# A change to a kernel

A Trainium2 kernel in raw Bass. Each change is traced through the code before it is run; then its result is given, and at the end why.

## The inputs

From the reference program:

~~~python
D_MODEL = 2048
BATCH = 1
SEQ = 512
DEPTH = 1
DEC_BATCH = 8
DEC_SEQ = 1
PAST_LEN = 4096
PAGE_SIZE = 128
MIX_WIDTH = D_MODEL
ATTN_WIDTH = MIX_WIDTH // 2
GMLP_WIDTH = MIX_WIDTH - ATTN_WIDTH
N_HEADS = 8
HEAD_DIM = ATTN_WIDTH // (2 * N_HEADS)
QK_DIM = 2 * HEAD_DIM
V_DIM = ATTN_WIDTH // N_HEADS
N_GROUPS = 8
GROUP_DIM = GMLP_WIDTH // N_GROUPS
CHUNK = 128
D_FF = 4 * D_MODEL
PLE_DIM = 256
Q_BLOCK = 128
IN_WIDTH = 3 * ATTN_WIDTH + 2 * GMLP_WIDTH
RMS_EPS = 1e-6
NEG_INF = -1e30
kernel_name = "hymba_diffattn_gmlp_decode_step"
_drawn_inputs = setup_inputs
def setup_inputs(seed: int = 0) -> dict:
    key = jax.random.key(seed)
    ks = jax.random.split(key, 32)
    n_pages = PAST_LEN // PAGE_SIZE
    n_used = DEC_BATCH * n_pages
    n_pool = n_used + max(1, n_used // 4)
    perm = jax.random.permutation(ks[0], n_pool)
    page_table = perm[:n_used].reshape(DEC_BATCH, n_pages).astype(jnp.int32)
    def nrm(k, shape, s):
        return jax.random.normal(k, shape, jnp.float32) * s
    def gain(k, shape):
        return 1.0 + 0.05 * jax.random.normal(k, shape, jnp.float32)
    return {
        "x_prompt": nrm(ks[1], (BATCH, SEQ, D_MODEL), 1.0),
        "x_sample": nrm(ks[2], (DEC_BATCH, DEC_SEQ, D_MODEL), 1.0),
        "cache_k": nrm(ks[3], (DEPTH, n_pool, PAGE_SIZE, N_HEADS, QK_DIM), 1.0),
        "cache_v": nrm(ks[4], (DEPTH, n_pool, PAGE_SIZE, N_HEADS, V_DIM), 1.0),
        "page_table": page_table,
        "p_prompt": nrm(ks[5], (DEPTH, BATCH, SEQ, PLE_DIM), 1.0),
        "p_sample": nrm(ks[6], (DEPTH, DEC_BATCH, DEC_SEQ, PLE_DIM), 1.0),
        "g_mix": gain(ks[7], (DEPTH, D_MODEL)),
        "w_in": nrm(ks[8], (DEPTH, D_MODEL, IN_WIDTH), D_MODEL ** -0.5),
        "lam_q1": nrm(ks[9], (DEPTH, HEAD_DIM), 0.1),
        "lam_k1": nrm(ks[10], (DEPTH, HEAD_DIM), 0.1),
        "lam_q2": nrm(ks[11], (DEPTH, HEAD_DIM), 0.1),
        "lam_k2": nrm(ks[12], (DEPTH, HEAD_DIM), 0.1),
        "g_sub": gain(ks[13], (DEPTH, V_DIM)),
        "g_v": gain(ks[14], (DEPTH, GMLP_WIDTH)),
        "w_s": nrm(ks[15], (DEPTH, N_GROUPS, CHUNK, CHUNK), CHUNK ** -0.5),
        "b_s": 1.0 + nrm(ks[16], (DEPTH, N_GROUPS, CHUNK), 0.1),
        "w_out": nrm(ks[17], (DEPTH, MIX_WIDTH, D_MODEL), MIX_WIDTH ** -0.5),
        "g_ffn": gain(ks[18], (DEPTH, D_MODEL)),
        "w_up": nrm(ks[19], (DEPTH, D_MODEL, D_FF), D_MODEL ** -0.5),
        "w_down": nrm(ks[20], (DEPTH, D_FF, D_MODEL), (1.5 * D_FF) ** -0.5),
        "g_ple": gain(ks[21], (DEPTH, D_MODEL)),
        "w_ple_gate": nrm(ks[22], (DEPTH, D_MODEL, D_MODEL), D_MODEL ** -0.5),
        "w_ple_proj": nrm(ks[23], (DEPTH, PLE_DIM, D_MODEL), PLE_DIM ** -0.5),
        "g_final": gain(ks[24], (D_MODEL,)),
    }
def setup_inputs(seed=0):
    import zlib
    import numpy as np
    out = dict(_drawn_inputs(seed))
    spreads = {}
    factors = {'lam_q1': 29.607, 'lam_k1': 47.893, 'g_ple': 8.0, 'lam_q2': 8.0, 'lam_k2': 8.0}
    for name, (base, spread) in spreads.items():
        noise = np.random.default_rng([zlib.crc32(name.encode()), seed]).standard_normal(out[name].shape)
        drawn = base * np.exp(spread * noise) if base else spread * noise
        out[name] = __import__('jax').numpy.asarray(drawn.astype(out[name].dtype))
    for name, factor in factors.items():
        out[name] = (out[name] * factor).astype(out[name].dtype)
    return out
~~~

## The kernel

This version passes the check below. Parts that the changes do not touch are left out, as marked.

~~~python
from contextlib import ExitStack
import concourse.bass as bass
from concourse import mybir
F32 = mybir.dt.float32
F32R = mybir.dt.float32r
I32 = mybir.dt.int32
ALU = mybir.AluOpType
ACT = mybir.ActivationFunctionType
AX = mybir.AxisListType
RMAX = bass.bass_isa.ReduceOp.max
RADD = bass.bass_isa.ReduceOp.add
ds = bass.ds
P = 128
# ... lines 14 to 17 left out
    def tensor(self, name, shape, dt=F32):
        size = 4
        for d in shape[1:]:
            size *= d
        size = (size + 31) // 32 * 32
        assert self.at + size <= self.end, (name, self.at + size - self.end)
        t = self.nc.alloc_sbuf_tensor_at(name, shape, dt, offset=self.at)
        self.at += size
        return t
# ... lines 27 to 32 left out
def build_layer(nc, x_prompt, x_sample, cache_k, cache_v, page_table, p_prompt, p_sample,
# ... lines 34 to 37 left out
    _, SEQ, D = x_prompt.shape
    NS = x_sample.shape[0]
    T = SEQ + NS
    KT = D // P
    NB = SEQ // P
    _, NPOOL, PAGE, H, QK = cache_k.shape
    HD = QK // 2
    NPG = page_table.shape[1]
    PAST = NPG * PAGE
    AW = H * QK
    G = w_s.shape[1]
# ... lines 49 to 57 left out
    DOWN, O_MAX, SS_OVER = 2.0 ** -20, 2.0 ** 76, 2.0 ** (128 - 40)
# ... lines 59 to 70 left out
    GVS_DONE = 14
    HOT = 2
# ... lines 73 to 92 left out
    with ExitStack() as ctx:
        def sem(name):
            return ctx.enter_context(nc.semaphore(name))
# ... lines 96 to 99 left out
        x_a, h_a, h_b, h_c = xmap.again(), hmap.again(), hmap.again(), hmap.again()
        x_hi = x_a.tensor("x_hi", [P, KT, T], F32R)
        x_lo = x_a.tensor("x_lo", [P, KT, T], F32R)
# ... lines 103 to 110 left out
        KEEP = 2816
        r_a = SbufMap(nc, rmap.at, rmap.end - KEEP)
        r_b = SbufMap(nc, rmap.at, rmap.end - KEEP)
        keep = SbufMap(nc, rmap.end - KEEP, rmap.end)
        ident = top.tensor("ident", [P, P])
        ones = top.tensor("ones", [P, P])
        gains = top.tensor("gains", [P, 4 * KT + G + 1])
        rstd = top.tensor("rstd", [P, T])
        sumsq = top.tensor("sumsq", [P, T])
        t1 = top.tensor("t1", [P, T])
        t2 = top.tensor("t2", [P, T])
        lam = top.tensor("lam", [P, 4])
        eps = top.tensor("eps", [P, 1])
        eps_down = top.tensor("eps_down", [P, 1])
        small = top.tensor("small", [P, 16])
        slope8 = top.tensor("slope8", [P, H])
        cmap = top.sub(2048)
        c_a, c_b = cmap.again(), cmap.again()
        dist = c_a.tensor("dist", [P, SEQ])
        x_blk = c_b.tensor("x_blk", [P, NB, P])
        xs_blk = top.tensor("xs_blk", [NS, P])
        qt = h_b.tensor("qt", [P, H, T])
        kt = h_b.tensor("kt", [P, H, T])
# ... lines 134 to 146 left out
        bias = r_a.tensor("bias", [P, NPG, H])
# ... lines 148 to 166 left out
        gt_s = keep.tensor("gt_s", [P, G, NS])
        gvs = keep.tensor("gvs", [P, G, NS])
# ... lines 169 to 176 left out
        d_old = ra.tensor("d_old", [P, 2, H, NS])
        d_self = ra.tensor("d_self", [P, 2, H, NS])
        kq = ra.tensor("kq", [P, H, NS])
        gnat_at = ra.again()
        vh = ra.tensor("vh", [P, HOT, NB, P])
        gnat = gnat_at.tensor("gnat", [NS, G * P])
        qh = ra.tensor("qh", [P, HOT, SEQ])
        kh = ra.tensor("kh", [P, HOT, SEQ])
        sc = ra.tensor("sc", [P, 2, 2, SEQ])
        pr = ra.tensor("pr", [P, 2, 2, SEQ])
        row_m = ra.tensor("row_m", [P, 2, 2])
        row_n = ra.tensor("row_n", [P, 2, 2])
        row_l = ra.tensor("row_l", [P, 2, 2])
        row_r = ra.tensor("row_r", [P, 2, 2])
# ... lines 191 to 197 stand in the diff
        gsc = g_a.tensor("gsc", [P, HOT, NB, P])
        ul = g_a.tensor("ul", [P, HOT, T])
        wsn = g_a.tensor("wsn", [P, HOT, P])
        wsm = g_a.tensor("wsm", [P, HOT, P])
# ... lines 202 to 209 stand in the diff
        pe_hi = x_b.tensor("pe_hi", [P, PKT, T], F32R)
        pe_lo = x_b.tensor("pe_lo", [P, PKT, T], F32R)
        pe_nat = x_b.tensor("pe_nat", [P, NB, PLE])
# ... lines 213 to 218 left out
        acc = ctx.enter_context(nc.psum_tensor("acc", [P, 2, 1024], F32))
        tp = ctx.enter_context(nc.psum_tensor("tp", [P, 2, 512], F32))
        side = ctx.enter_context(nc.psum_tensor("side", [P, 1024], F32))
# ... lines 222 to 265 left out
        qh_ready, kh_ready = sem("qh_ready"), sem("kh_ready")
        bh_ready = sem("bh_ready")
        s_done = sem("s_done")
        s_left = sem("s_left_psum")
        nmax_ready = sem("nmax_ready")
# ... lines 271 to 276 left out
        pv_done = sem("pv_done")
        ot_ready = sem("ot_ready")
        merge = sem("merge")
        merge_pe = sem("merge_pe")
        merge_act = sem("merge_act")
        merge_pool = sem("merge_pool")
        clamped = sem("clamped")
        sq_ready = sem("sq_ready")
# ... lines 285 to 292 stand in the diff
        group_in = [sem(f"group_in{e}") for e in range(HOT)]
        masked = sem("masked")
        ws_turned = sem("ws_turned")
        wst_ready = sem("wst_ready")
        gsc_ready = sem("gsc_ready")
        mixed = sem("mixed")
        gated_u = sem("gated_u")
# ... lines 300 to 358 left out
        def wait_apart(eng, semaphore, value):
            eng.wait_ge(semaphore, value)
            eng.sem_inc(waited[eng.engine], 1)
        BLOCKS, TURNS = HOT * NB, HOT * NB + HOT
        @block.sync
        def _(sp):
# ... lines 365 to 367 left out
            def page(src, ring, landed, used, number, g):
# ... lines 369 to 522 left out
        def _(act):
# ... lines 524 to 536 left out
            for x in range(X_GROUPS):
# ... lines 538 to 542 left out
                if gg == 3:
                    act.wait_ge(x_in[t % 2], 16 * (t // 2 + 1))
                    act.activation(acc[0:n, :, :].rearrange("p a n -> p (a n)"), x_nat[0:n, t % 2, :], ACT.Square,
                                   accum_out=small[0:n, t:t + 1]).then_inc(x_squared, 1)
# ... lines 547 to 550 left out
            for b, part in enumerate((slice(0, SEQ), slice(SEQ, T))):
                act.wait_ge(tp_done[b], BEFORE[b])
                act.activation(rstd[:, part], tp[:, b, 0:part.stop - part.start], ACT.Sqrt, bias=eps[:, :],
                               scale=1.0 / D).then_inc(tp_free[b], 1)
# ... lines 555 to 562 left out
            def q_over_partitions(i):
                for b in range(2):
# ... lines 565 to 567 left out
                    act.activation(q_all[:, b * 512:(b + 1) * 512], tp[:, b, :], ACT.Copy).then_inc(tp_free[b], 1)
            def values_nat(i):
                act.wait_ge(v_used, 4 + NPG * i + NPG)
                act.activation(o_nat[:, :], side[0:2 * H, :], ACT.Copy).then_inc(o_copied, 1)
            def main(i, first=False):
                for s in range(SLOTS):
# ... lines 574 to 598 left out
                    if s == 3:
                        wait_stored(pair, e)
                        act.activation(kt[:, ds(i, 1), :], k_z[:, :].unsqueeze(1), ACT.Copy).then_inc(kz_copied, 1)
# ... lines 602 to 604 left out
                    if s == 11:
# ... lines 606 to 610 left out
                        act.activation(u_act[:, :], g_act[:, :], ACT.Square).then_inc(g_squared, 1)
# ... lines 612 to 623 left out
            with act.Fori(1, NS) as i:
# ... lines 625 to 627 left out
            act.activation(s_self[:, :, :, :], tp[:, 0, 0:2 * H * NS].rearrange("p (m h s) -> p m h s", m=2, h=H),
                           ACT.Copy, scale=SCALE).then_inc(tp_free[0], 1)
            act.wait_ge(merge, 4)
            act.activation(d_old[:, :, :, :], d_old[:, :, :, :], ACT.Exp).then_inc(merge_act, 1)
            act.activation(d_self[:, :, :, :], d_self[:, :, :, :], ACT.Exp).then_inc(merge_act, 1)
            act.wait_ge(tp_done[1], MERGE[1] + 1)
# ... lines 634 to 639 stand in the diff
            act.wait_ge(merge_act, 3)
            act.dma_start(gs_out, gnat[:, :]).then_inc(out_gs, 16)
# ... lines 642 to 701 stand in the diff
            def squares(i, n):
                wait_apart(act, ss_added, n + 1)
                act.activation(t2[:, :].unsqueeze(1), res[:, ds(i, 1), :], ACT.Square).then_inc(res_sq, 1)
            with act.Fori(0, KT // 2) as i:
# ... lines 706 to 716 left out
            def up(c):
                with act.Fori(0, KT // 2) as j:
                    for e in range(2):
# ... lines 720 to 724 left out
                        act.activation(t2[:, :], t1[:, :], ACT.Square).then_inc(relu_sq, 1)
# ... lines 726 to 743 left out
            for k in range(PKT):
                for b in range(2):
                    n = (0, SEQ) if b == 0 else (SEQ, T)
                    act.wait_ge(tp_done[b], LATE[b] + k + 1)
                    act.activation(pe_hi[:, k, n[0]:n[1]], tp[:, b, 0:n[1] - n[0]], ACT.Copy).then_inc(pe_hi_done, 1)
# ... lines 749 to 753 left out
            def ple(i, first=False, last=False):
                for e in range(2):
# ... lines 756 to 758 left out
                    act.activation(wp_hi[:, :, :], wp_raw[:, e, :, :], ACT.Copy).then_inc(wp_hi_done, 1)
# ... lines 760 to 765 left out
                    act.activation(gated[:, :], t1[:, :], ACT.Sigmoid).then_inc(gate_ready, 1)
# ... lines 767 to 774 left out
            act.activation(small[:, 0:NB], side[:, 0:NB], ACT.Sqrt, bias=eps[:, :], scale=1.0 / D).then_inc(y_norm, 1)
# ... lines 776 to 782 left out
        def _(dve):
            def split_lo(pair, e, p):
                n = 2 * pair + e
                dve.wait_ge(whi_done, PIECES * n + p + 1)
                ks = slice(p * PK, (p + 1) * PK)
                dve.tensor_tensor(w_lo[:, ks, :], w_raw[:, e, ks, :], w_hi[:, ks, :].bitcast(F32), ALU.subtract
# ... lines 789 to 791 left out
            dve.sem_inc(wlo_done, L_CREDIT)
            dve.sem_inc(stored, 2)
            dve.sem_inc(tp_free[0], 1)
# ... lines 795 to 806 stand in the diff
            dve.sem_inc(wp_used, 1)
            dve.sem_inc(proj_left, 1)
            dve.sem_inc(g_summed, 1)
# ... lines 810 to 823 left out
            def x_low(x):
# ... lines 825 to 829 left out
                dve.tensor_tensor(x_lo[:, 4 * gg:4 * gg + 4, to], src, x_hi[:, 4 * gg:4 * gg + 4, to].bitcast(F32),
                                  ALU.subtract).then_inc(x_lo_done, 1)
# ... lines 832 to 879 left out
            def score(i, g):
                n = NPG * i + g
                page = k_page[:, g % 4, :]
# ... lines 883 to 905 left out
            def main(i, first=False):
                for b in range(2):
                    dve.wait_ge(tp_free[b], tp_index(("q", b), b, i - 1) + 2)
                for s in range(SLOTS):
# ... lines 910 to 936 left out
                    if s == 12:
                        dve.wait_ge(g_squared, i + 1)
                        dve.wait_ge(g_summed, i + 1)
                        dve.tensor_tensor(sumsq[:, :], sumsq[:, :], u_act[:, :], ALU.add).then_inc(g_summed, 1)
# ... lines 941 to 943 left out
                dve.wait_ge(k_used, 4 + NPG * i + NPG)
                dve.scalar_tensor_tensor(srow[:, :, :].rearrange("p g (h m) -> p (g h) m", m=2),
                                         s_raw[:, :, :].rearrange("p g (h m) -> p (g h) m", m=2), SCALE,
                                         bias[:, :, :].rearrange("p g h -> p (g h)").unsqueeze(2).broadcast_to(
                                             [P, NPG * H, 2]), ALU.mult, ALU.add).then_inc(scored, 1)
# ... lines 949 to 961 left out
            def mstep(ins):
                nonlocal steps
                steps += 1
                ins.then_inc(merge, 1)
            def after():
                dve.wait_ge(merge, steps)
# ... lines 968 to 973 left out
            for m in range(2):
                ins = dve.tensor_tensor(m_new[:, m, :, :], s_self[:, m, :, :], by_map(m_seq)[:, m, :, :], ALU.max)
            mstep(ins)
            after()
            for m in range(2):
                ins = dve.tensor_tensor(d_old[:, m, :, :], by_map(m_seq)[:, m, :, :], m_new[:, m, :, :], ALU.subtract)
# ... lines 980 to 982 left out
            dve.wait_ge(merge_act, 2)
# ... lines 984 to 997 left out
            mstep(dve.tensor_tensor(gvs[:, :, :], gt_s[:, :, :],
                                    gains[:, 4 * KT:4 * KT + G].unsqueeze(2).broadcast_to([P, G, NS]), ALU.mult))
            after()
            assert steps == GVS_DONE
            mstep(dve.tensor_tensor(gt_s[:, :, :], gvs[:, :, :], w_first[:, :].unsqueeze(2).broadcast_to([P, G, NS]),
                                    ALU.mult))
            after()
            mstep(dve.tensor_tensor(gt_s[:, :, :], gt_s[:, :, :], b_first[:, :].unsqueeze(2).broadcast_to([P, G, NS]),
# ... lines 1006 to 1011 stand in the diff
                ins = dve.tensor_tensor(d_old[:, m, :, :], by_map(o_seq)[:, m, :, :], d_old[:, m, :, :], ALU.mult)
            mstep(ins)
            after()
            mstep(dve.tensor_tensor(d_old[:, :, :, :], d_old[:, :, :, :], s_self[:, :, :, :], ALU.add))
            after()
            mstep(dve.tensor_tensor(d_old[:, :, :, :], d_old[:, :, :, :], m_new[:, :, :, :], ALU.mult))
# ... lines 1018 to 1035 stand in the diff
                    dve.wait_ge(wt_turned, n + 1)
                    dve.wait_ge(p_ready, 2 * n + 2)
                    dve.reciprocal(row_r[:, j % 2, :], row_l[:, j % 2, :]).then_inc(rl_ready, 1)
                    dve.wait_ge(rl_ready, 2 * n + 1)
                    dve.tensor_scalar(row_r[:, j % 2, 1:2], row_r[:, j % 2, 1:2], lam[:, 2:3], None, ALU.mult
                                      ).then_inc(rl_ready, 1)
                    dve.tensor_scalar(wc[:, j % 2, 0:keys], pr[:, j % 2, 0, 0:keys], row_r[:, j % 2, 0:1], None,
                                      ALU.mult).then_inc(w1_ready, 1)
                    dve.wait_ge(w1_ready, n + 1)
# ... lines 1045 to 1061 stand in the diff
                        combine(j - 1)
                    if 2 <= j < 2 + HOT:
                        dve.wait_ge(group_in[j - 2], 64 * i + 64)
# ... lines 1065 to 1118 stand in the diff
                                         a_hi[:, ds(i, 1), :].bitcast(F32), ALU.mult, ALU.subtract
                                         ).then_inc(a_lo_done, 1)
            def add_squares(n):
                dve.wait_ge(res_sq, n + 1)
                dve.wait_ge(ss_added, n + 1)
                dve.tensor_tensor(sumsq[:, :], sumsq[:, :], t2[:, :], ALU.add).then_inc(ss_added, 1)
            dve.memset(sumsq[:, :], 0.0).then_inc(ss_added, 1)
            with dve.Fori(0, KT // 2) as i:
                for e in range(2):
# ... lines 1128 to 1131 left out
                    dve.tensor_copy(res[:, ds(n, 1), :], tokens(acc[:, e, :]).unsqueeze(1)).then_inc(stored, 1)
                    next_input(n, n, KT)
                    add_squares(n)
            def norm(n):
                dve.wait_ge(norm_root, n)
                dve.reciprocal(rstd[:, :], rstd[:, :]).then_inc(norm_ready, 1)
# ... lines 1138 to 1154 left out
            def down(c, last=False):
                with dve.Fori(0, KT // 2) as j:
                    for e in range(2):
# ... lines 1158 to 1162 left out
                        dve.tensor_tensor(res[:, ds(i, 1), :], res[:, ds(i, 1), :], tokens(acc[:, e, :]).unsqueeze(1),
                                          ALU.add).then_inc(stored, 1)
# ... lines 1165 to 1172 left out
            for k in range(PKT):
                for b in range(2):
                    n = (0, SEQ) if b == 0 else (SEQ, T)
                    dve.wait_ge(pe_hi_done, 2 * k + b + 1)
                    dve.tensor_tensor(pe_lo[:, k, n[0]:n[1]], tp[:, b, 0:n[1] - n[0]], pe_hi[:, k, n[0]:n[1]].bitcast(F32),
                                      ALU.subtract).then_inc(tp_free[b], 1)
            norm(2)
            def ys_out(n):
                dve.wait_ge(tp_done[1], LATE[1] + PKT + n + 1)
                dve.tensor_copy(ys_nat[:, ds(n * P, P)], tp[0:NS, 1, 0:P]).then_inc(tp_free[1], 1)
# ... lines 1183 to 1222 left out
        def _(pe):
            def piece(pair, e, p, hi, lo, ready=None, more=False):
# ... lines 1225 to 1228 left out
                for k in range(p * PK, (p + 1) * PK):
                    if ready is not None:
                        ready(k)
                    for w, x in ((w_hi, hi), (w_hi, lo), (w_lo, hi)):
                        for a, b in HALF:
                            first = k == 0 and w is w_hi and x is hi and not more
                            last = k == KT - 1 and w is w_lo
# ... lines 1236 to 1238 left out
            def turn(out, src, n=P):
                return pe.transpose(out, src, ident[0:n, 0:n])
# ... lines 1241 to 1260 left out
            pe.matmul(tp[:, 1, 0:NS], ones[0:NS, :], t2[0:NS, 0:NS], start=True, stop=True).then_inc(tp_done[1], 1)
# ... lines 1262 to 1272 left out
            def weigh(i, g):
                if g == 0:
                    pe.wait_ge(probs_ready, i + 1)
                    pe.wait_ge(values_left, i + 1)
                pe.wait_ge(v_in[g % 4], 16 * (NPG // 4) * i + 16 * (g // 4 + 1))
                for b in range(2):
                    cols = slice(b * 512, (b + 1) * 512)
                    ins = pe.matmul(side[0:2 * H, cols], probs[:, g, :], v_page[:, g % 4, cols],
                                    start=(g == 0), stop=(g == NPG - 1), skip_group_check=True)
                ins.then_inc(v_used, 1)
# ... lines 1283 to 1288 left out
            def turn_unit(i, s):
# ... lines 1290 to 1297 left out
                if s != 13:
                    pe.wait_ge(tp_free[1], tp_index(("samples", s), 1, i) + 1)
                    turn(tp[0:NS, 1, 0:P], src[:, SEQ:T]).then_inc(tp_done[1], 1)
# ... lines 1301 to 1316 left out
            pe.wait_ge(merge, 1)
            pe.wait_ge(merge_pool, 3)
            pe.wait_ge(tp_free[0], MERGE[0] + 1)
            for m in range(2):
                ins = pe.matmul(tp[:, 0, m * H * NS:(m + 1) * H * NS], halves[:, m, :],
                                kq[:, :, :].rearrange("p h s -> p (h s)"), start=True, stop=True)
            ins.then_inc(tp_done[0], 1)
            pe.wait_ge(g_summed, G + 1)
            pe.wait_ge(tp_free[1], MERGE[1] + 1)
            for c in range(NB):
                pe.matmul(tp[:, 1, c:c + 1], sumsq[:, c * P:(c + 1) * P], ones[:, 0:1], start=True, stop=True)
            pe.matmul(tp[:, 1, 8:8 + NS], ones[:, :], sumsq[:, SEQ:T], start=True, stop=True).then_inc(tp_done[1], 1)
            for g in range(NPG):
                weigh(NS - 1, g)
            turn_values(NS - 1)
            pe.wait_ge(merge, GVS_DONE)
            for g in range(G):
# ... lines 1334 to 1346 stand in the diff
                                  kh[half, e, 0:keys], start=True, stop=True).then_inc(s_done, 1)
                def turn_weights(j):
                    n = 2 * NB * i + j
                    pe.wait_ge(wc_ready, n + 1)
                    pe.wait_ge(wt_ready, n + 1)
                    for c in range(j % NB + 1):
                        ins = turn(tp[:, j % 2, c * P:(c + 1) * P], wc[:, j % 2, c * P:(c + 1) * P])
                    ins.then_inc(wt_turned, 1)
                def values(j):
                    n = 2 * NB * i + j
                    e, k = j // NB, j % NB + 1
                    pe.wait_ge(wt_ready, n + 3)
                    pe.wait_ge(ot_ready, n + 1)
# ... lines 1360 to 1370 stand in the diff
                    pe.wait_ge(wst_ready, HOT * i + e + 1)
                    pe.wait_ge(gsc_ready, HOT * i + e + 1)
                    for c in range(NB):
                        ins = pe.matmul(acc[:, e, 512 + c * P:512 + (c + 1) * P], gsc[:, e, c, :], wst[:, e, :],
                                        start=True, stop=True)
                    ins.then_inc(mixed, 1)
                scores(0)
                scores(1)
                for j in range(BLOCKS):
                    if j + 2 < BLOCKS:
                        scores(j + 2)
                    else:
                        turn_spatial(j + 2 - BLOCKS)
                    turn_weights(j)
                    if j >= 1:
                        values(j - 1)
                mix(0)
# ... lines 1388 to 1406 stand in the diff
                    n = 2 * i + e
                    pe.wait_ge(stored, OUT0 + n + 1)
                    pe.wait_ge(xblk_in, 32 * n + 32)
                    for c in range(NB):
                        pe.matmul(acc[:, e, SPLIT + c * P:SPLIT + (c + 1) * P], x_blk[:, c, :], ident[:, :],
                                  start=(c % 2 == 0), stop=False, skip_group_check=True)
                    pe.matmul(acc[:, e, SPLIT + SEQ:SPLIT + T], xs_blk[:, :], ident[0:NS, 0:NS], start=False, stop=False,
                              skip_group_check=True).then_inc(xblk_used, 1)
                    for p in range(PIECES):
                        piece(OUT0 // 2 + i, e, p, x_hi, x_lo, more=True)
# ... lines 1417 to 1439 left out
            for k in range(PKT):
# ... lines 1441 to 1445 left out
                turn(tp[:, 1, 0:NS], pes_nat[:, k * P:(k + 1) * P], NS).then_inc(tp_done[1], 1)
            def turn_result(n):
# ... lines 1448 to 1453 left out
                turn(tp[0:NS, 1, 0:P], hgf[:, SEQ:T]).then_inc(tp_done[1], 1)
# ... lines 1455 to 1510 left out
~~~

## The check

Each version is built for the chip and then run in the instruction-level simulator with its race detector on. The run must end, and the outputs must be finite and agree with the reference within bounds. A version can fail by a data race, a semaphore race, a deadlock, NaN or inf, wrong values, a read of memory that it has not written, or a refusal by the build. The simulator fills memory that was never written with NaN and refuses most reads of bytes that still belong to an earlier tile.

## Change 1, to the kernel above

~~~diff
--- before.py
+++ after.py
@@ -191,7 +191,10 @@
         bh = r_b.tensor("bh", [P, HOT, SEQ])
         wc = r_b.tensor("wc", [P, 2, SEQ])
         wt = r_b.tensor("wt", [P, 2, NB, P])
-        ot = r_b.tensor("ot", [P, H, T])
+        o_tok = r_b.tensor("o_tok", [P, H, NB, P])
+        o_smp = r_b.tensor("o_smp", [P, H, NS])
+        o_sq = r_b.tensor("o_sq", [P, P])
+        ssq = r_b.tensor("ssq", [P, H, NB])
         g_a = SbufMap(nc, xmap.at, xmap.at + H * T * 4)
         g_b = SbufMap(nc, xmap.at + KT * T * 4, xmap.at + (KT + H) * T * 4)
         gn = g_a.tensor("gn", [P, HOT, NB, P])
@@ -202,8 +205,9 @@
         wst = g_a.tensor("wst", [P, HOT, P])
         bb = g_b.tensor("bb", [P, HOT, P])
         sg = g_b.tensor("sg", [P, HOT, T])
-        on = h_c.tensor("on", [P, HOT, T])
-        rr = h_c.tensor("rr", [P, HOT, NB + NS])
+        on = h_c.tensor("on", [P, HOT, NB, P])
+        rp = h_c.tensor("rp", [P, H, NB])
+        rs = h_c.tensor("rs", [P, H, NS])
         x_b = xmap.again()
         y_nat = x_b.tensor("y_nat", [P, NB, D])
         ys_nat = x_b.tensor("ys_nat", [NS, D])
@@ -285,8 +289,7 @@
         ms_done = sem("ms_done")
         ms_left = sem("ms_left_psum")
         rn_ready = sem("rn_ready")
-        dg_ready = sem("dg_ready")
-        spread = sem("spread")
+        on_turned = sem("on_turned")
         on_ready = sem("on_ready")
         attn_hi = sem("attn_hi")
         attn_lo = sem("attn_lo")
@@ -634,6 +637,11 @@
             act.activation(small[:, 0:NB], tp[:, 1, 0:NB], ACT.Sqrt, bias=eps[:, :], scale=1.0 / (G * P))
             act.activation(small[:, 8:8 + NS], tp[:, 1, 8:8 + NS], ACT.Sqrt, bias=eps[:, :],
                            scale=1.0 / (G * P)).then_inc(tp_free[1], 1)
+            def q_head(h, e):
+                act.activation(qh[:, e, :], qt[:, h, 0:SEQ].rearrange("p a n -> p (a n)"), ACT.Copy
+                               ).then_inc(qh_ready, 1)
+            for e in range(HOT):
+                q_head(slice(e, e + 1), e)
             values_nat(NS - 1)
             act.wait_ge(merge_pe, 1)
             act.activation(gnat[:, :], acc[0:NS, 0, :], ACT.Copy).then_inc(merge_act, 1)
@@ -642,60 +650,66 @@
             act.wait_ge(v_used, 4 + NPG * NS)
             for s in (out_k, out_ks, out_v, out_vs, out_g, out_u):
                 act.wait_ge(s, 16 * H)
-            with act.Fori(0, H // HOT) as i:
-                for e in range(HOT):
-                    act.wait_ge(s_left, TURNS * i + 1)
-                    act.activation(qh[:, e, :], qt[:, ds(HOT * i + e, 1), 0:SEQ].rearrange("p a n -> p (a n)"),
-                                   ACT.Copy).then_inc(qh_ready, 1)
+            act.wait_ge(clamped, 1)
+            act.activation(d_self[:, 0, :, :], o_smp[:, :, :], ACT.Square, scale=DOWN).then_inc(sq_ready, 1)
+            def attend(i, last=False):
                 def weights_out(j):
-                    n = 2 * NB * i + j
+                    n = BLOCKS * i + j
                     act.wait_ge(wt_turned, n + 3)
                     act.wait_ge(pv_done, n + 1)
                     k = j % NB + 1
                     act.activation(wt[:, j % 2, 0:k, :], tp[:, j % 2, 0:k * P].rearrange("p (c n) -> p c n", c=k),
                                    ACT.Copy).then_inc(wt_ready, 1)
-                def values_out(j):
-                    n = 2 * NB * i + j
-                    act.wait_ge(pv_done, n + 3)
-                    act.activation(ot[:, ds(HOT * i + j // NB, 1), j % NB * P:(j % NB + 1) * P],
-                                   side[:, (j % 2) * 512:(j % 2) * 512 + P].unsqueeze(1), ACT.Copy
-                                   ).then_inc(ot_ready, 1)
-                for j in range(2 * NB):
-                    n = 2 * NB * i + j
+                def square_sum(j):
+                    h = ds(HOT * i + j // NB, 1)
+                    act.wait_ge(sq_ready, BLOCKS * i + j + 1)
+                    wait_apart(act, ot_ready, BLOCKS * i + j + 3)
+                    act.activation(o_sq[:, :].unsqueeze(1), o_tok[:, h, j % NB, :], ACT.Square, scale=DOWN,
+                                   accum_out=ssq[:, h, j % NB]).then_inc(sq_ready, 1)
+                for j in range(BLOCKS):
                     keys = (j % NB + 1) * P
-                    act.wait_ge(nmax_ready, n + 1)
+                    act.wait_ge(nmax_ready, BLOCKS * i + j + 1)
                     for m in range(2):
                         act.activation(pr[:, j % 2, m, 0:keys], sc[:, j % 2, m, 0:keys], ACT.Exp, scale=SCALE,
                                        bias=row_n[:, j % 2, m:m + 1], accum_out=row_l[:, j % 2, m:m + 1]
                                        ).then_inc(p_ready, 1)
                     if j >= 1:
                         weights_out(j - 1)
-                    if j >= 2:
-                        values_out(j - 2)
+                    if j >= 4:
+                        square_sum(j - 4)
+                    if j == NB + 1 and not last:
+                        q_head(ds(HOT * i + HOT, 1), 0)
                     if j >= BLOCKS - HOT:
                         e = j - (BLOCKS - HOT)
                         act.wait_ge(ws_turned, HOT * i + e + 1)
                         act.activation(wst[:, e, :], acc[:, e, 0:P], ACT.Copy).then_inc(wst_ready, 1)
-                weights_out(2 * NB - 1)
-                values_out(2 * NB - 2)
-                values_out(2 * NB - 1)
+                if not last:
+                    q_head(ds(HOT * i + HOT + 1, 1), 1)
+                weights_out(BLOCKS - 1)
+                for j in range(BLOCKS - 4, BLOCKS):
+                    square_sum(j)
                 for e in range(HOT):
                     act.wait_ge(gated_u, 4 + 2 * (HOT * i + e) + 2)
                     act.activation(x_hi[:, ds(H + HOT * i + e, 1), :], sg[:, e, :].unsqueeze(1), ACT.Copy
                                    ).then_inc(gate_hi, 1)
+            with act.Fori(0, H // HOT - 1) as i:
+                attend(i)
+            attend(H // HOT - 1, last=True)
+            act.wait_ge(sq_ready, 1 + H * NB)
+            act.activation(rp[:, :, :], ssq[:, :, :], ACT.Sqrt, bias=eps_down[:, :], scale=1.0 / QK
+                           ).then_inc(ms_left, 1)
+            act.wait_ge(ms_done, 1)
+            act.activation(rs[:, :, :], side[:, 0:H * NS].rearrange("p (h s) -> p h s", h=H), ACT.Sqrt,
+                           bias=eps_down[:, :], scale=1.0 / QK).then_inc(ms_left, 1)
             act.wait_ge(gate_lo, G)
             with act.Fori(0, H // HOT) as i:
                 for e in range(HOT):
-                    act.wait_ge(clamped, HOT * i + e + 1)
-                    act.activation((t1, t2)[e][:, :], on[:, e, :], ACT.Square, scale=DOWN).then_inc(sq_ready, 1)
-                for e in range(HOT):
-                    act.wait_ge(ms_done, HOT * i + e + 1)
-                    act.activation(rr[:, e, :], tp[:, e, 0:NB + NS], ACT.Sqrt, bias=eps_down[:, :],
-                                   scale=1.0 / QK).then_inc(ms_left, 1)
-                for e in range(HOT):
-                    act.wait_ge(on_ready, HOT * i + e + 1)
-                    act.activation(x_hi[:, ds(HOT * i + e, 1), :], on[:, e, :].unsqueeze(1), ACT.Copy
+                    n = HOT * i + e
+                    act.wait_ge(on_turned, n + 1)
+                    act.activation(x_hi[:, ds(n, 1), 0:SEQ], tp[:, e, :].unsqueeze(1), ACT.Copy, scale=lam[:, 3:4]
                                    ).then_inc(attn_hi, 1)
+            act.wait_ge(on_ready, 1 + H)
+            act.activation(x_hi[:, 0:H, SEQ:T], rs[:, :, :], ACT.Copy).then_inc(attn_hi, 1)
             def next_input(i, g0):
                 act.activation(a_hi[:, ds(i, 1), :], res[:, ds(i, 1), :], ACT.Copy,
                                scale=gains[:, ds(g0 + i, 1)]).then_inc(a_hi_done, 1)
@@ -795,12 +809,11 @@
             dve.sem_inc(tp_free[1], 1)
             dve.sem_inc(k_times_q, 1)
             dve.sem_inc(values_left, 1)
-            dve.sem_inc(s_left, 3)
+            dve.sem_inc(s_left, 2)
             dve.sem_inc(wt_turned, 2)
             dve.sem_inc(wt_ready, 2)
             dve.sem_inc(pv_done, 2)
             dve.sem_inc(ot_ready, 2)
-            dve.sem_inc(attn_lo, 2)
             dve.sem_inc(gated_u, 4)
             dve.sem_inc(xblk_used, 1)
             dve.sem_inc(wp_lo_done, 2)
@@ -1006,6 +1019,11 @@
                                     ALU.add))
             mstep(dve.tensor_scalar(lam[:, 3:4], gains[:, 4 * KT + G:4 * KT + G + 1], (1.0 - LAM_INIT) * DOWN, None,
                                     ALU.mult))
+            def k_head(h, e):
+                dve.tensor_copy(kh[:, e, :], kt[:, h, 0:SEQ].rearrange("p a n -> p (a n)")).then_inc(kh_ready, 1)
+                dve.tensor_scalar(bh[:, e, :], dist[:, :], slope8[:, h], None, ALU.mult).then_inc(bh_ready, 1)
+            for e in range(HOT):
+                k_head(slice(e, e + 1), e)
             keep_values(NS - 1)
             dve.wait_ge(values_left, 1 + NS)
             for m in range(2):
@@ -1018,18 +1036,11 @@
             after()
             for s in (out_k, out_ks, out_v, out_vs, out_g, out_u):
                 dve.wait_ge(s, 16 * H)
-            mstep(dve.scalar_tensor_tensor(ot[:, :, SEQ:T], d_old[:, 1, :, :], lam[:, 2:3], d_old[:, 0, :, :],
+            mstep(dve.scalar_tensor_tensor(o_smp[:, :, :], d_old[:, 1, :, :], lam[:, 2:3], d_old[:, 0, :, :],
                                            ALU.mult, ALU.add))
             after()
-            with dve.Fori(0, H // HOT) as i:
-                for e in range(HOT):
-                    h = HOT * i + e
-                    dve.wait_ge(s_left, TURNS * i + 1)
-                    dve.tensor_copy(kh[:, e, :], kt[:, ds(h, 1), 0:SEQ].rearrange("p a n -> p (a n)")
-                                    ).then_inc(kh_ready, 1)
-                    dve.tensor_scalar(bh[:, e, :], dist[:, :], slope8[:, ds(h, 1)], None, ALU.mult
-                                      ).then_inc(bh_ready, 1)
-                dve.wait_ge(bh_ready, HOT * i + HOT)
+            dve.tensor_scalar(o_smp[:, :, :], o_smp[:, :, :], O_MAX, -O_MAX, ALU.min, ALU.max).then_inc(clamped, 1)
+            def attend(i, last=False):
                 def combine(j):
                     n = 2 * NB * i + j
                     keys = (j % NB + 1) * P
@@ -1045,17 +1056,38 @@
                     dve.wait_ge(rl_ready, 2 * n + 2)
                     dve.scalar_tensor_tensor(wc[:, j % 2, 0:keys], pr[:, j % 2, 1, 0:keys], row_r[:, j % 2, 1:2],
                                              wc[:, j % 2, 0:keys], ALU.mult, ALU.add).then_inc(wc_ready, 1)
-                for j in range(2 * NB):
-                    n = 2 * NB * i + j
-                    e, qb = j // NB, j % NB
-                    keys = (qb + 1) * P
+                def out(j):
+                    dve.wait_ge(pv_done, BLOCKS * i + j + 3)
+                    dve.tensor_scalar(o_tok[:, ds(HOT * i + j // NB, 1), j % NB, :],
+                                      side[:, (j % 2) * 512:(j % 2) * 512 + P].unsqueeze(1), O_MAX, -O_MAX,
+                                      ALU.min, ALU.max).then_inc(ot_ready, 1)
+                def gate(e):
+                    n = HOT * i + e
+                    dve.wait_ge(mixed, n + 1)
+                    dve.scalar_tensor_tensor(sg[:, e, 0:SEQ].rearrange("p (c n) -> p c n", c=NB),
+                                             acc[:, e, 512:512 + SEQ].rearrange("p (c n) -> p c n", c=NB),
+                                             gains[:, ds(4 * KT + n, 1)],
+                                             bb[:, e, :].unsqueeze(1).broadcast_to([P, NB, P]),
+                                             ALU.mult, ALU.add).then_inc(s_left, 1)
+                    dve.tensor_tensor(sg[:, e, SEQ:T].unsqueeze(1), gt_s[:, ds(n, 1), :], ul[:, e, SEQ:T].unsqueeze(1),
+                                      ALU.mult).then_inc(gated_u, 1)
+                    dve.wait_ge(s_left, TURNS * i + BLOCKS + e + 3)
+                    dve.tensor_tensor(sg[:, e, 0:SEQ], sg[:, e, 0:SEQ], ul[:, e, 0:SEQ], ALU.mult).then_inc(gated_u, 1)
+                for j in range(BLOCKS):
+                    n = BLOCKS * i + j
+                    e = j // NB
+                    keys = (j % NB + 1) * P
+                    if j >= 3:
+                        out(j - 3)
+                    if j % NB == 0:
+                        dve.wait_ge(bh_ready, HOT * i + e + 1)
                     wait_apart(dve, s_done, 2 * n + 2)
                     for m in range(2):
                         ins = dve.tensor_tensor_reduce(sc[:, j % 2, m, 0:keys], acc[:, j % 2, m * 512:m * 512 + keys],
                                                        bh[:, e, SEQ - keys:SEQ], 1.0, NEG * 8, ALU.add, ALU.max,
                                                        row_m[:, j % 2, m:m + 1])
                     ins.then_inc(s_left, 1)
-                    dve.wait_ge(s_left, TURNS * i + j + 4)
+                    dve.wait_ge(s_left, TURNS * i + j + 3)
                     dve.tensor_scalar(row_n[:, j % 2, :], row_m[:, j % 2, :], -SCALE, None, ALU.mult
                                       ).then_inc(nmax_ready, 1)
                     if j >= 1:
@@ -1065,54 +1097,53 @@
                         dve.tensor_tensor(gsc[:, j - 2, :, :], gn[:, j - 2, :, :],
                                           rg_nat[:, :].unsqueeze(2).broadcast_to([P, NB, P]), ALU.mult
                                           ).then_inc(gsc_ready, 1)
-                combine(2 * NB - 1)
-                for e in range(HOT):
-                    n = HOT * i + e
-                    dve.wait_ge(mixed, n + 1)
-                    dve.scalar_tensor_tensor(sg[:, e, 0:SEQ].rearrange("p (c n) -> p c n", c=NB),
-                                             acc[:, e, 512:512 + SEQ].rearrange("p (c n) -> p c n", c=NB),
-                                             gains[:, ds(4 * KT + n, 1)],
-                                             bb[:, e, :].unsqueeze(1).broadcast_to([P, NB, P]),
-                                             ALU.mult, ALU.add).then_inc(s_left, 1)
-                    dve.tensor_tensor(sg[:, e, SEQ:T].unsqueeze(1), gt_s[:, ds(n, 1), :], ul[:, e, SEQ:T].unsqueeze(1),
-                                      ALU.mult).then_inc(gated_u, 1)
-                    dve.wait_ge(s_left, TURNS * i + BLOCKS + e + 4)
-                    dve.tensor_tensor(sg[:, e, 0:SEQ], sg[:, e, 0:SEQ], ul[:, e, 0:SEQ], ALU.mult).then_inc(gated_u, 1)
+                    if j == NB + 1 and not last:
+                        k_head(ds(HOT * i + HOT, 1), 0)
+                combine(BLOCKS - 1)
+                if not last:
+                    k_head(ds(HOT * i + HOT + 1, 1), 1)
+                out(BLOCKS - 3)
+                out(BLOCKS - 2)
+                gate(0)
+                out(BLOCKS - 1)
+                gate(1)
                 for e in range(HOT):
                     n = HOT * i + e
                     dve.wait_ge(gate_hi, n + 1)
                     dve.tensor_tensor(x_lo[:, ds(H + n, 1), :], sg[:, e, :].unsqueeze(1),
                                       x_hi[:, ds(H + n, 1), :].bitcast(F32), ALU.subtract).then_inc(gate_lo, 1)
+            with dve.Fori(0, H // HOT - 1) as i:
+                attend(i)
+            attend(H // HOT - 1, last=True)
+            dve.wait_ge(ms_left, 1)
+            dve.reciprocal(rp[:, :, :], rp[:, :, :]).then_inc(rn_ready, 1)
+            dve.wait_ge(rn_ready, 1)
+            dve.scalar_tensor_tensor(rp[:, :, :], ssq[:, :, :], SS_OVER, rp[:, :, :], ALU.is_lt, ALU.mult
+                                     ).then_inc(rn_ready, 1)
+            dve.wait_ge(rn_ready, 2)
             with dve.Fori(0, H // HOT) as i:
                 for e in range(HOT):
                     n = HOT * i + e
-                    dve.wait_ge(attn_lo, n + 1)
-                    dve.tensor_scalar(on[:, e, :].unsqueeze(1), ot[:, ds(n, 1), :], O_MAX, -O_MAX, ALU.min, ALU.max
-                                      ).then_inc(clamped, 1)
-                for e in range(HOT):
-                    n = HOT * i + e
-                    dve.wait_ge(ms_left, n + 1)
-                    dve.reciprocal(rr[:, e, :], rr[:, e, :]).then_inc(rn_ready, 1)
-                    dve.wait_ge(rn_ready, 2 * n + 1)
-                    dve.scalar_tensor_tensor(rr[:, e, :], tp[:, e, 0:NB + NS], SS_OVER, rr[:, e, :], ALU.is_lt, ALU.mult
-                                             ).then_inc(rn_ready, 1)
-                    dve.wait_ge(rn_ready, 2 * n + 2)
-                    dve.tensor_tensor((t1, t2)[e][:, 0:SEQ].rearrange("p (c n) -> p c n", c=NB),
-                                      ident[:, :].unsqueeze(1).broadcast_to([P, NB, P]),
-                                      rr[:, e, 0:NB].unsqueeze(2).broadcast_to([P, NB, P]), ALU.mult
-                                      ).then_inc(dg_ready, 1)
-                for e in range(HOT):
-                    n = HOT * i + e
-                    dve.wait_ge(spread, n + 1)
-                    dve.scalar_tensor_tensor(on[:, e, 0:SEQ], on[:, e, 0:SEQ], lam[:, 3:4], acc[:, e, 0:SEQ],
-                                             ALU.mult, ALU.mult)
-                    dve.scalar_tensor_tensor(on[:, e, SEQ:T], on[:, e, SEQ:T], lam[:, 3:4], rr[:, e, NB:NB + NS],
-                                             ALU.mult, ALU.mult).then_inc(on_ready, 1)
+                    dve.tensor_tensor(on[:, e, :, :].unsqueeze(1), o_tok[:, ds(n, 1), :, :],
+                                      rp[:, ds(n, 1), :].unsqueeze(3).broadcast_to([P, 1, NB, P]), ALU.mult
+                                      ).then_inc(on_ready, 1)
                 for e in range(HOT):
                     n = HOT * i + e
                     dve.wait_ge(attn_hi, n + 1)
-                    dve.tensor_tensor(x_lo[:, ds(n, 1), :], on[:, e, :].unsqueeze(1), x_hi[:, ds(n, 1), :].bitcast(F32),
-                                      ALU.subtract).then_inc(attn_lo, 1)
+                    dve.scalar_tensor_tensor(x_lo[:, ds(n, 1), 0:SEQ], tp[:, e, :].unsqueeze(1), lam[:, 3:4],
+                                             x_hi[:, ds(n, 1), 0:SEQ].bitcast(F32), ALU.mult, ALU.subtract
+                                             ).then_inc(attn_lo, 1)
+            dve.wait_ge(ms_left, 2)
+            dve.reciprocal(rs[:, :, :], rs[:, :, :]).then_inc(rn_ready, 1)
+            dve.wait_ge(rn_ready, 3)
+            dve.scalar_tensor_tensor(rs[:, :, :], side[:, 0:H * NS].rearrange("p (h s) -> p h s", h=H), SS_OVER,
+                                     rs[:, :, :], ALU.is_lt, ALU.mult).then_inc(rn_ready, 1)
+            dve.wait_ge(rn_ready, 4)
+            dve.scalar_tensor_tensor(rs[:, :, :], o_smp[:, :, :], lam[:, 3:4], rs[:, :, :], ALU.mult, ALU.mult
+                                     ).then_inc(on_ready, 1)
+            dve.wait_ge(attn_hi, H + 1)
+            dve.tensor_tensor(x_lo[:, 0:H, SEQ:T], rs[:, :, :], x_hi[:, 0:H, SEQ:T].bitcast(F32), ALU.subtract
+                              ).then_inc(attn_lo, 1)
             def next_input(i, n, g0):
                 dve.wait_ge(a_hi_done, n + 1)
                 dve.scalar_tensor_tensor(a_lo[:, ds(i, 1), :], res[:, ds(i, 1), :], gains[:, ds(g0 + i, 1)],
@@ -1334,13 +1365,14 @@
                 ins = turn(acc[0:NS, 0, g * P:(g + 1) * P], gvs[:, g, :])
             ins.then_inc(merge_pe, 1)
             with pe.Fori(0, H // HOT) as i:
-                pe.wait_ge(qh_ready, HOT * i + HOT)
-                pe.wait_ge(kh_ready, HOT * i + HOT)
                 def scores(j):
                     n = 2 * NB * i + j
                     e, qb = j // NB, j % NB
                     keys = (qb + 1) * P
-                    pe.wait_ge(s_left, TURNS * i + j + 2)
+                    if qb == 0:
+                        pe.wait_ge(qh_ready, HOT * i + e + 1)
+                        pe.wait_ge(kh_ready, HOT * i + e + 1)
+                    pe.wait_ge(s_left, TURNS * i + j + 1)
                     for m in range(2):
                         half = slice(m * HD, (m + 1) * HD)
                         pe.matmul(acc[:, j % 2, m * 512:m * 512 + keys], qh[half, e, qb * P:(qb + 1) * P],
@@ -1360,11 +1392,11 @@
                     if j % NB == 0:
                         pe.wait_ge(vh_in[e], 16 * i + 16)
                     for c in range(k):
-                        ins = pe.matmul(side[:, (j % 2) * 512:(j % 2) * 512 + P], vh[:, e, c, :], wt[:, j % 2, c, :],
+                        ins = pe.matmul(side[:, (j % 2) * 512:(j % 2) * 512 + P], wt[:, j % 2, c, :], vh[:, e, c, :],
                                         start=(c == 0), stop=(c == k - 1))
                     ins.then_inc(pv_done, 1)
                 def turn_spatial(e):
-                    pe.wait_ge(s_left, TURNS * i + BLOCKS + e + 2)
+                    pe.wait_ge(s_left, TURNS * i + BLOCKS + e + 1)
                     pe.wait_ge(masked, HOT * i + e + 1)
                     turn(acc[:, e, 0:P], wsm[:, e, :]).then_inc(ws_turned, 1)
                 def mix(e):
@@ -1388,19 +1420,16 @@
                 values(BLOCKS - 1)
                 mix(1)
             pe.wait_ge(ot_ready, 2 + H * NB)
+            pe.wait_ge(sq_ready, 1)
+            pe.matmul(side[:, 0:H * NS], ones[:, :], d_self[:, 0, :, :].rearrange("p h s -> p (h s)"),
+                      start=True, stop=True).then_inc(ms_done, 1)
             with pe.Fori(0, H // HOT) as i:
                 for e in range(HOT):
-                    pe.wait_ge(sq_ready, HOT * i + e + 1)
-                    sq = (t1, t2)[e]
+                    pe.wait_ge(on_ready, HOT * i + e + 1)
                     for c in range(NB):
-                        pe.matmul(tp[:, e, c:c + 1], sq[:, c * P:(c + 1) * P], ones[:, 0:1], start=True, stop=True)
-                    pe.matmul(tp[:, e, NB:NB + NS], ones[:, :], sq[:, SEQ:T], start=True, stop=True
-                              ).then_inc(ms_done, 1)
-                for e in range(HOT):
-                    pe.wait_ge(dg_ready, HOT * i + e + 1)
-                    pe.matmul(acc[:, e, 0:SEQ], ones[:, :], (t1, t2)[e][:, 0:SEQ], start=True, stop=True
-                              ).then_inc(spread, 1)
-            pe.wait_ge(attn_lo, 2 + H)
+                        ins = turn(tp[:, e, c * P:(c + 1) * P], on[:, e, c, :])
+                    ins.then_inc(on_turned, 1)
+            pe.wait_ge(attn_lo, 1 + H)
             pe.wait_ge(gate_lo, G)
             with pe.Fori(0, KT // 2) as i:
                 for e in range(2):
~~~

### Trace

1. The diff, in order.
- Buffers in `r_b`: `ot` becomes `o_tok`, `o_smp`, `o_sq`, `ssq`. In `h_c`, `on` is reshaped and `rr` becomes `rp`, `rs`.
- Semaphores: `dg_ready` and `spread` go, `on_turned` comes.
- ACT merge: `q_head` for heads 0 and 1 (`qt` to `qh`, `qh_ready`) moves ahead of `values_nat(NS - 1)` and of the `gnat` copy.
- ACT attention: `values_out` goes, `square_sum` comes, and later `q_head` calls sit inside the turn. The last turn is peeled. The norm tail is rewritten over `rp`, `rs`, `tp`, `side`.
- DVE credits: `s_left` 3 becomes 2, `attn_lo` 2 becomes 0.
- DVE merge: `k_head` for heads 0 and 1 (`kh`, `bh`) moves ahead of `keep_values(NS - 1)` and the `out_*` waits.
- DVE attention: `out(j)` clamps `side` into `o_tok`, and `gate(e)` is interleaved. The norm tail is rewritten.
- PE: the `qh_ready`/`kh_ready` waits move into `scores`, `s_left` constants drop by one, `values` operands are swapped, and the tail transposes `on` into `tp`.

2. Space. `ot` took 8·520·4 = 16640 B. The new four take 16384 + 256 + 512 + 128 = 17280 B, so `r_b` grows by 640 B. `h_c` goes from 4160 + 96 = 4256 B to 4096 + 128 + 256 = 4480 B. The map limits are left out, so no total can be formed. The growth is small.

3. `s_left` counts, with TURNS = 10 and BLOCKS = 8. Is the credit of 2 consistent? After block j of turn i the value is 2 + 10i + j + 1, and DVE waits for `TURNS * i + j + 3`: equal. `scores(2)` at i=0 needs 3, which is block 0 reduced. `scores(0)` at i=1 needs 11, which is 2 + 8 + `gate(0)`: right for `acc[:, 0]`. `turn_spatial(1)` needs 10, which is blocks 0 to 7. `gate(1)` waits for 12 and has 2 + 10. The counts close.

4. Weighted values. `wt[:, j % 2, c, :]` holds keys on partitions and tokens on columns, and `vh` holds keys by dims. A matmul computes lhsT.T @ rhs, so the result is tokens by dims, as `o_tok` expects. Slot reuse: `values(j)` waits `ot_ready` n+1, and with credit 2 that means `out(j-2)` is done. `out(j)` waits `pv_done` n+3, the (n+1)th real increment over its credit of 2. Both are right.

5. Can the interleaving deadlock? DVE at j=3 runs `out(0)`. PE issues `values(0)` in its trip 1, after `scores(3)` and `turn_weights(1)`. `scores(3)` needs `s_left` 4, block 1. `turn_weights(1)` needs `combine(1)`, which DVE ran at j=2. ACT's `weights_out(0)` runs at its j=1. No cycle. At the end, `out(7)` needs `values(7)`, issued after `mix(0)`. That needs `wst` 0 and `wt` 7, which ACT gives without `gate`. At the same end `values(7)` needs `out(5)`, which precedes it on DVE. No cycle. ACT `square_sum(j-4)` needs `out(j-4)`, issued by DVE at j-1.

6. Reuse of `qh`/`kh` inside the loop. At ACT j=5 `q_head(...,0)` overwrites `qh[:,0]` after `nmax_ready` for block 5. DVE gives that after `s_done` of `scores(5)`, and PE matmuls complete in program order, so `scores(0..3)` have read head 0. On DVE, `k_head` at j=5 follows `wait_apart(dve, s_done, 2 * n + 2)` of block 5. Head 1 is replaced after block 7. These close.

7. The first heads, before the loop. What did the old `qh_ready` wait carry besides `qh`? The old ACT order was:
`act.wait_ge(merge_pe, 1)`, `act.activation(gnat[:, :], acc[0:NS, 0, :], ACT.Copy).then_inc(merge_act, 1)`, then the `qh` copies with `qh_ready`. PE's old `pe.wait_ge(qh_ready, HOT * i + HOT)` at i=0 therefore stood behind the `gnat` read of `acc`.

The new ACT order is `q_head(0)`, `q_head(1)` (`qh_ready` = 2), `values_nat(NS - 1)`, wait `merge_pe`, `gnat` copy. So `qh_ready` no longer says anything about that copy.

8. Does another wait of PE cover it? After the eight turns into `acc[0:NS, 0, g * P:(g + 1) * P]` comes `ins.then_inc(merge_pe, 1)`, then the loop and `scores(0)`. Its waits at i=0, j=0 are:
- `qh_ready >= 1`: given by ACT before the `gnat` copy.
- `kh_ready >= 1`: given by DVE's `k_head`, which follows the `lam[:, 3:4]` mstep. A DVE wait for `merge_act` 3 before the `GVS_DONE` step would be impossible, because the third increment needs `merge_pe`, which needs `merge` 14. Between that step and `k_head` the lines printed wait only through `after()` on `merge`.
- `s_left >= 1`: the starting credit is 2, so it passes at once.

Then `pe.matmul(acc[:, 0, 0:128], qh..., start=True)` and `acc[:, 0, 512:640]` write partitions 0-127. ACT reads partitions 0-7 of `acc[:, 0, 0:1024]`, both 2 KiB banks of slot 0. The writes overlap the bytes read and share both banks and quadrant 0.

9. Could ACT's copy be ordered through `merge_pe` in the other direction? `merge_pe` makes ACT wait for PE, not PE for ACT. PE passes its own increment and needs nothing from the copy. `values(0)` does wait for ACT through `wt_ready`, but only after `scores(0)` to `scores(3)` have been issued. By the Trainium skill's PSUM page, a TensorE write beside a ScalarE read of one bank and quadrant is a collision with no arbitration. The race stands on every build; the timing is also close, since ACT copies 1024 columns while PE has only the `kh` wait in front of it.

10. `bh` is written in `r_b` before the waits for `out_k` and the others. `r_b` starts where `r_a` starts, so another overlap with buffers still in use is possible. The layout of `r_a` and the stores is left out, so nothing rests on this.

11. Tail. `ssq` is complete at `sq_ready >= 1 + H * NB` = 33: one sample square plus 32. `rp` is reciprocated and masked with waits 1 and 2 on `rn_ready`. `on_turned`, `attn_hi` and `attn_lo` run to 8, 9, 9, matching `attn_lo, 1 + H`. `tp[:, e, :]` is rewritten for i+1 only after `on_ready` of i+1, which DVE issues behind its own `tp` reads, themselves behind `attn_hi`. Does that issue order prove the e=1 `tp` read complete? PE's turn for n+2 waits `on_ready`, an increment that strict-FIFO DVE gives for a later instruction. This closes. `side[:, 0:64]` is written after `ot_ready` 34. No value fault appears.

12. Weighing. The certain fault is early: `scores(0)` of the first turn writes `acc[:, 0]` while the `gnat` copy out of the same banks is unordered, because `qh_ready` moved ahead of that copy. A second overlap through `bh` is possible only. The counts, operand shapes and deadlock checks hold. The forecast is a data race reported at PSUM `acc`.

Verdict before the run: it fails with a data race (chance of passing: 4 in 100).

### Result

The version failed with a data race.

~~~text
PsumBankConflict: PSUM bank conflict (core 0): Activation READ(acc) and the earlier PE WRITE(acc) both use PSUM bank 0, partitions 0-31, and nothing orders them: the earlier instruction is PE instruction #4648 and engine Activation is only synchronized with PE instructions through #4647.
Prior Instruction I-9479 :  PE Matmult wait:S[s_left_psum]>=R[PE_tmp_9476] out=[dt.float32@acc_set:[[2048, 128], [1, 128]]] in=[dt.float32@kh_118_set:[[1024, 64], [1, 128]], dt.float32@qh_117_set:[[1024, 64], [1, 128]]] start_tensor_calc=True stop_tensor_calc=True tile_size=(64, 128) tile_position=(0, 0)  update:S[s_done]++1
Current Instruction I-4419 : ACT Activation wait:S[merge_pe]>=1 out=[dt.float32@gnat_116_set:[[1024, 8], [1, 1024]]] in=[dt.float32@acc_set:[[2048, 8], [1, 1024]], 0, 1, 0] func=ActivationFunctionType.Copy  update:S[merge_act]++1
~~~

## Trying a fix

Steps 7 and 8 found this. Activation I-4419 is the `gnat` copy, waiting `merge_pe` 1; PE I-9479 is the first `scores` matmul, #4648, beyond #4647. PE needs a wait for that copy's third `merge_act` increment before the loop, leaving the early `q_head` calls intact.

~~~diff
--- before.py
+++ after.py
@@ -1365,4 +1365,5 @@
                 ins = turn(acc[0:NS, 0, g * P:(g + 1) * P], gvs[:, g, :])
             ins.then_inc(merge_pe, 1)
+            pe.wait_ge(merge_act, 3)
             with pe.Fori(0, H // HOT) as i:
                 def scores(j):
~~~

The two `Exp` activations and the `gnat` copy supply the three increments, and PE has already issued everything the copy needs, so the wait orders `acc` without a cycle. It costs no space or credit. The main remaining risk is the early `bh` write ahead of the `out_*` waits, whose overlap rests on left-out layout lines; other races may also have been hidden. Chance of passing: 70 in 100.

The patched version passed the check.

The run confirms that the added wait removes the reported conflict; the patched version was not run on a chip. It cures the fault, since PE's `acc` writes now follow the `gnat` read. It holds the first `scores` behind that copy, as the passing kernel did, while the early `q_head` and `k_head` calls stay. Putting `q_head` behind the copy would also order the pair, but would undo ACT's hoist. The forecast's `bh` overlap was a guess at left-out layout.

## Why change 1 failed

In the passing kernel ACT made its first `qh` copies behind the `gnat` copy, so PE's wait on `qh_ready` also held the first `scores` behind that read of `acc`.

The deciding rule comes from the check's message and the Trainium skill's PSUM page: a TensorE write and a ScalarE read of one bank and quadrant must be ordered. On a chip, if they overlap in time, they collide unarbitrated, with an error and mostly wrong reads, and `scores` may overwrite `gs_out` data before it is copied.

The trace in hindsight. Steps 7 and 8 decided it, and both hold.

Step 10's doubt about the early `bh` write rested on left-out layout. The patched version leaves `k_head` where it was and passed, so the simulator found nothing there; the chip is not settled by that. The counts of steps 3 to 6 and 11 stand in the patched version as well.

To carry over. When an instruction that signals a consumer is hoisted above another access on the same engine, list what its semaphore also proved to the consumer. Check that the consumer's first conflicting access is still ordered after the one passed over, directly or through a chain of waits. In PSUM, two engines conflict wherever they share a bank and quadrant, even at different bytes.
